# A change to a kernel

A Trainium2 kernel in Tile. Each change is traced through the code before it is run; then its result is given, and at the end why.

## The inputs

From the reference program:

~~~python
D_MODEL = 1024
BATCH = 1
SEQ = 1024
DEPTH = 2
N_A_LAYERS = DEPTH // 2
N_B_LAYERS = DEPTH - N_A_LAYERS
HG_HEADS = 8
HG_DIM = D_MODEL // HG_HEADS
HG_CHUNK = 32
SW_Q_HEADS = 16
SW_KV_HEADS = 4
SW_HEAD_DIM = D_MODEL // SW_Q_HEADS
SW_GROUP = SW_Q_HEADS // SW_KV_HEADS
SW_WINDOW = 128
REL_BUCKETS = 32
REL_MAX_DIST = 128
FFN_DIM = 2816
CONV_WIDTH = 3
ALPHA = (2.0 * DEPTH) ** 0.25
BETA = (8.0 * DEPTH) ** -0.25
LN_EPS = 1e-5
RMS_EPS = 1e-6
kernel_name = "yoco_hgrn2_swa_sink_convffn"
_drawn_inputs = setup_inputs
def setup_inputs(seed: int = 0) -> dict:
    key = jax.random.key(seed)
    ks = jax.random.split(key, 24)
    D, F = D_MODEL, FFN_DIM
    kv_dim = SW_KV_HEADS * SW_HEAD_DIM
    nrm = jax.random.normal
    x = nrm(ks[0], (BATCH, SEQ, D), jnp.float32)
    hgrn_w_in = nrm(ks[1], (N_A_LAYERS, D, 4 * D), jnp.float32) * D ** -0.5
    hgrn_w_in = hgrn_w_in.at[..., 2 * D:3 * D].multiply(BETA)
    hgrn_lb_logits = nrm(ks[2], (N_A_LAYERS + 1, D), jnp.float32) * 0.5
    hgrn_gnorm_w = 1.0 + 0.02 * nrm(ks[3], (N_A_LAYERS, HG_DIM), jnp.float32)
    hgrn_w_out = nrm(ks[4], (N_A_LAYERS, D, D), jnp.float32) * D ** -0.5 * BETA
    swa_w_q = nrm(ks[5], (N_B_LAYERS, D, D), jnp.float32) * D ** -0.5
    swa_sinks = nrm(ks[6], (N_B_LAYERS, SW_Q_HEADS), jnp.float32) * 0.5
    swa_w_out = nrm(ks[7], (N_B_LAYERS, D, D), jnp.float32) * D ** -0.5 * BETA
    shared_w_kv = nrm(ks[8], (D, 2 * kv_dim), jnp.float32) * D ** -0.5
    shared_w_kv = shared_w_kv.at[:, kv_dim:].multiply(BETA)
    rel_bias = nrm(ks[9], (REL_BUCKETS, SW_Q_HEADS), jnp.float32) * 0.5
    ffn_w_in = nrm(ks[10], (DEPTH, D, 2 * F), jnp.float32) * D ** -0.5 * BETA
    ffn_conv_w = nrm(ks[11], (DEPTH, CONV_WIDTH, 2 * F), jnp.float32) * CONV_WIDTH ** -0.5
    ffn_conv_b = nrm(ks[12], (DEPTH, 2 * F), jnp.float32) * 0.02
    ffn_w_out = nrm(ks[13], (DEPTH, F, D), jnp.float32) * F ** -0.5 * BETA
    ln_mix_g = 1.0 + 0.02 * nrm(ks[14], (DEPTH, D), jnp.float32)
    ln_mix_b = 0.02 * nrm(ks[15], (DEPTH, D), jnp.float32)
    ln_ffn_g = 1.0 + 0.02 * nrm(ks[16], (DEPTH, D), jnp.float32)
    ln_ffn_b = 0.02 * nrm(ks[17], (DEPTH, D), jnp.float32)
    return {"x": x, "hgrn_w_in": hgrn_w_in, "hgrn_lb_logits": hgrn_lb_logits,
            "hgrn_gnorm_w": hgrn_gnorm_w, "hgrn_w_out": hgrn_w_out,
            "swa_w_q": swa_w_q, "swa_sinks": swa_sinks, "swa_w_out": swa_w_out,
            "shared_w_kv": shared_w_kv, "rel_bias": rel_bias,
            "ffn_w_in": ffn_w_in, "ffn_conv_w": ffn_conv_w, "ffn_conv_b": ffn_conv_b,
            "ffn_w_out": ffn_w_out, "ln_mix_g": ln_mix_g, "ln_mix_b": ln_mix_b,
            "ln_ffn_g": ln_ffn_g, "ln_ffn_b": ln_ffn_b}
def setup_inputs(seed=0):
    import zlib
    import numpy as np
    out = dict(_drawn_inputs(seed))
    spreads = {}
    factors = {'hgrn_lb_logits': 4.483,
     'hgrn_gnorm_w': 25.717,
     'swa_sinks': 37.944,
     'rel_bias': 4.733,
     'ffn_conv_b': 8.0}
    for name, (base, spread) in spreads.items():
        noise = np.random.default_rng([zlib.crc32(name.encode()), seed]).standard_normal(out[name].shape)
        drawn = base * np.exp(spread * noise) if base else spread * noise
        out[name] = __import__('jax').numpy.asarray(drawn.astype(out[name].dtype))
    for name, factor in factors.items():
        out[name] = (out[name] * factor).astype(out[name].dtype)
    return out
~~~

## The kernel

This version passes the check below. Parts that the changes do not touch are left out, as marked.

~~~python
from contextlib import ExitStack, nullcontext
import numpy as np
import concourse.bass as bass
import concourse.tile as tile
from concourse import mybir
from concourse._compat import with_exitstack
from concourse.masks import make_identity
F32 = mybir.dt.float32
F32R = mybir.dt.float32r
U8 = mybir.dt.uint8
AF = mybir.ActivationFunctionType
ALU = mybir.AluOpType
P = 128
S = 1024
D = 1024
NB = S // P
KC = D // P
NH = 8
FF = 2816
NF = FF // P
ALPHA = float(4.0 ** 0.25)
LN_EPS = 1e-5
RMS_EPS = 1e-6
NEG = -3.0e38
BUCKETS = (list(range(16)) + [16] * 3 + [17] * 2 + [18] * 3 + [19] * 3 + [20] * 4 + [21] * 4
# ... lines 26 to 46 left out
class Order:
    def __init__(self):
        self.t = 0.0
        self.chains = []
    def spawn(self, gen, delay=0.0):
        task = [self.t + delay, gen]
        self.chains.append(task)
        return task
    def step(self, task):
        try:
            wait = next(task[1])
            task[0] = self.t + wait
        except StopIteration:
            task[1] = None
            self.chains.remove(task)
    def tick(self):
        for task in sorted(self.chains, key=lambda k: k[0]):
            if task[0] <= self.t:
                self.step(task)
    def finish(self, tasks):
        for task in tasks:
            while task[1] is not None:
                self.step(task)
@with_exitstack
def trunk(ctx: ExitStack, tc: tile.TileContext, a: dict, out: bass.AP):
    nc = tc.nc
    PS = bass.MemoryType.PSUM
    od = Order()
    EN = mybir.EngineType
    cp = ctx.enter_context(tc.tile_pool(name="cp", bufs=1))
    sm = ctx.enter_context(tc.tile_pool(name="sm", bufs=2))
    mmp = ctx.enter_context(tc.tile_pool(name="mmp", bufs=4, space=PS))
    axp = ctx.enter_context(tc.tile_pool(name="axp", bufs=2, space=PS))
    drp = ctx.enter_context(tc.tile_pool(name="drp", bufs=1, space=bass.MemoryType.DRAM))
    T = cp.tile([P, 2, KC, S], F32R, name="T")
    Y = cp.tile([P, 8, D], F32, name="Y")
    HL = cp.tile([P, 12, 1024], F32R, name="HL")
    ident = cp.tile([P, P], F32, name="ident")
    nhalf = cp.tile([P, 1], F32, name="nhalf")
    par = cp.tile([P, 81], F32, name="par")
    cwt = cp.tile([P, 2, 4, 2 * NF], F32, name="cwt")
    lbt = cp.tile([P, 2, NH], F32, name="lbt")
    msk = cp.tile([P, 8, P], U8, name="msk")
    ones = cp.tile([P, P], F32R, name="ones")
    h2d = drp.tile([P, 8, D], F32, name="h2d")
    ynd = drp.tile([P, 8, D], F32, name="ynd")
    gd = drp.tile([P, NF, S], F32, name="gd")
    rbd = drp.tile([16, P, 2 * P], F32, name="rbd")
    bsd = [drp.tile([P, FF // 256, 2, D], F32, name=f"bsd{l}") for l in range(2)]
    def psmm():
        return mmp.tile([P, 512], F32, name="psmm")
    def psax():
        return axp.tile([P, 1024], F32, name="psax")
    def urgent():
        return tc.high_priority(offset=300)
    ring = {"hl": 4, "raw": 0}
    tail, place = {}, {}
    def raw_tail(pool):
        tail["raw"] = [pool.tile([P, 1024], F32, name=f"raw{i}") for i in range(3)]
    def hl_at(i):
        return HL[:, 2 * i:2 * i + 2, :]
    def load(loads):
        raw = tail["raw"][ring["raw"] % 3]
        ring["raw"] += 1
        for view, src in loads(raw):
            nc.sync.dma_start(view, src)
        return raw
    def low_part(lo, src, hi, eng):
        make = lambda e: e.tensor_tensor(lo, src, hi.bitcast(F32), op=ALU.subtract)
        if isinstance(eng, list):
            eng.append(lambda: make(nc.vector))
        else:
            return make(eng or nc.vector)
    def split_into(hl, raw, eng=None):
        nc.scalar.copy(hl[:, 0], raw)
        low_part(hl[:, 1], raw, hl[:, 0], eng)
        return hl
    def split_raw(raw, eng=None):
        ring["hl"] += 1
        return split_into(hl_at((ring["hl"] - 1) % 6), raw, eng)
    def unit(loads, eng=None):
        return split_raw(load(loads), eng)
    def col_unit(w, c0, eng=None):
        wv = w.rearrange("(kc p) c -> p kc c", p=P)
        hl = unit(lambda r: [(r.rearrange("p (k c) -> p k c", k=KC), wv[:, :, c0:c0 + P])], eng)
        return hl.rearrange("p h (k c) -> p h k c", k=KC)
    def mm3(ps, st, mv, start, stop, n=512):
        nc.tensor.matmul(ps, st(0), mv(0), start=start, stop=False)
        nc.tensor.matmul(ps, st(0), mv(1), start=False, stop=False)
        nc.tensor.matmul(ps, st(1), mv(0), start=False, stop=stop)
        od.t += 3 * n / 2365.0
    def mm32(ps, lhsT, rhs, start=True, stop=True, cost=0.218, **kw):
        nc.tensor.matmul(ps, lhsT, rhs, start=start, stop=stop, **kw)
        od.t += cost
    def tr(ps, src):
        nc.tensor.transpose(ps, src, ident)
        od.t += 0.109
    def proj_T(hl, half, ps):
        for kc in range(KC):
            mm3(ps, lambda i: hl[:, i, kc, :], lambda i: T[:, i, kc, half * 512:(half + 1) * 512],
                kc == 0, kc == KC - 1)
            od.tick()
    def proj_tok(us, tp, ps):
        for i in range(2):
            for kc in range(KC):
                mm3(ps[:, i * 256:(i + 1) * 256], lambda j: T[:, j, kc, (2 * tp + i) * P:(2 * tp + i + 1) * P],
                    lambda j: us[kc // 4][:, j, kc % 4, :], kc == 0, kc == KC - 1, n=256)
                od.tick()
    def split(hi, lo, src, eng=None):
        nc.scalar.copy(hi, src)
        return low_part(lo, src, hi, eng)
    def split_scaled(hi, lo, src, scale):
        nc.scalar.activation(hi, src, AF.Copy, scale=scale)
        nc.vector.scalar_tensor_tensor(lo, src, scale, hi.bitcast(F32), op0=ALU.mult, op1=ALU.subtract)
    half_stats = {}
    def ln_half(tb, i):
        if tb not in half_stats:
            half_stats[tb] = sm.tile([P, 2, 6], F32, name="st", bufs=8)
        nc.vector.bn_stats(half_stats[tb][:, i, :], Y[:, tb, i * 512:(i + 1) * 512])
    def ln_stats(tb):
        st = half_stats.pop(tb)
        mv = sm.tile([P, 2], F32, name="mv")
        rs = sm.tile([P, 1], F32, name="rs")
        nc.vector.bn_aggr(mv, st)
        nc.vector.tensor_scalar(rs, mv[:, 1:2], 1.0, LN_EPS, op0=ALU.mult, op1=ALU.add)
        nc.gpsimd.tensor_tensor(rs, rs, nhalf, op=ALU.pow)
        return mv, rs
    def ln_normal(tb, on_scalar=False):
        y = Y[:, tb, :]
        mv, rs = ln_stats(tb)
        if on_scalar:
            ms = sm.tile([P, 1], F32, name="ms")
            nc.gpsimd.tensor_scalar(ms, mv[:, 0:1], -1.0, None, op0=ALU.mult)
            nc.gpsimd.tensor_tensor(ms, ms, rs, op=ALU.mult)
            nc.scalar.activation(y, y, AF.Identity, bias=ms, scale=rs)
            return
        for q in range(2):
            yq = y[:, q * 512:(q + 1) * 512]
            nc.vector.tensor_scalar(yq, yq, mv[:, 0:1], rs, op0=ALU.subtract, op1=ALU.mult)
    def ln_turn(tb, hf, gcol, bcol, banks, on_vector=0, halves=range(2)):
        for q in halves:
            ps = banks(q)
# ... lines 189 to 198 left out
    def ln_mid(tb, gcol, bcol):
        ln_normal(tb)
        yield 11.0 if tb < 4 else 9.0
        hf = place["hf"](tb)
        for q in range(2):
            ln_turn(tb, hf, gcol, bcol, lambda _: psax()[:, :512], 2, (q,))
            if q == 0:
                yield 1.2
        ts = slice(tb * P, (tb + 1) * P)
        split(T[:, 0, :, ts], T[:, 1, :, ts], hf)
    def ln_rows(tbs, rows, wait, spill):
        for tb in tbs:
            for h in range(2):
                y = Y[:, tb, h * 512:(h + 1) * 512]
                nc.vector.tensor_tensor(y, y, rows[0][h], op=ALU.mult)
                nc.gpsimd.tensor_tensor(y, y, rows[1][h], op=ALU.add)
            nc.sync.dma_start(spill[:, tb, :], Y[:, tb, :])
            yield wait
    def ln_last(tb, rows):
        y = Y[:, tb, :]
        mv, rs = ln_stats(tb)
        n = 1 if tb < NB - 1 else 2
        parts = [slice(h * D // n, (h + 1) * D // n) for h in range(n)]
        for hs in parts:
            nc.vector.scalar_tensor_tensor(y[:, hs], y[:, hs], mv[:, 0:1], rows[0][:, hs],
                                           op0=ALU.subtract, op1=ALU.mult)
        for hs in parts:
            nc.vector.scalar_tensor_tensor(y[:, hs], y[:, hs], rs, rows[1][:, hs], op0=ALU.mult, op1=ALU.add)
            nc.sync.dma_start(out[0, tb * P:(tb + 1) * P, hs], y[:, hs])
    def row_tiles(tiles, g, b):
        for r, v in zip(tiles, (g, b)):
            nc.sync.dma_start(r, bass.AP(tensor=v.tensor, offset=v.offset, ap=[[0, P], [1, D]]))
        return tiles
    def Y_to_T(h0, h1, t0, t1, eng=None):
        ts = slice(t0 * P, t1 * P)
        split(T[:, 0, h0:h1, ts], T[:, 1, h0:h1, ts], Y[:, h0:h1, ts], eng)
    def out_loads(rows, dh, kcs):
        return lambda r: [(r.rearrange("p (k c) -> p k c", c=512)[p0:p0 + n, i, :], src[:, dh * 512:(dh + 1) * 512])
                          for i, kc in enumerate(kcs) for p0, n, src in rows(kc)]
    def out_unit(rows, u, eng=None):
        hl = unit(out_loads(rows, 0, (2 * u, 2 * u + 1)), eng)
        return [hl[:, :, :512], hl[:, :, 512:]]
    def out_late(us, rows, u, TX):
        raw = load(out_loads(rows, 1, (2 * u, 2 * u + 1)))
        place = TX[:, u // 2].rearrange("p h k n -> p (h k n)")[:, u % 2 * 2048:(u % 2 + 1) * 2048]
        pair = place.rearrange("p (b h n) -> p h b n", b=2, h=2)
        split(pair[:, 0], pair[:, 1], raw.rearrange("p (b n) -> p b n", b=2))
        for b in range(2):
            us.append(place[:, b * 1024:(b + 1) * 1024].rearrange("p (h n) -> p h n", h=2))
    def out_part(ps, us, tb, kcs, first=0, last=KC - 1):
        for kc in kcs:
            mm3(ps, lambda j: T[:, j, kc, tb * P:(tb + 1) * P], lambda j: us[kc][:, j, :], kc == first, kc == last)
            od.tick()
# ... lines 252 to 255 left out
        for tb, ps in enumerate(begun):
# ... lines 257 to 280 left out
    sub, add = ALU.subtract, ALU.add
    tt = nc.vector.tensor_tensor
    def piece(j):
        t = HL[:, j, :] if j < 12 else tail["R"][:, j - 12, :]
        return t.rearrange("p (h n) -> p h n", h=2)
    class Up:
        def __init__(self, l, pool, rx):
            self.l, self.rx = l, rx
            self.wv = a["ffn_w_in"][l].rearrange("(kc p) c -> p kc c", p=P)
            self.TX = pool.tile([P, 3, 2, 4, 512], F32R, name="TX")
            self.W, self.raw, self.pieces = {}, {}, 0
        def ln(self, tb, gcol, bcol):
# ... lines 293 to 316 left out
            split(self.TX[:, :2, 0, :, ts], self.TX[:, :2, 1, :, ts], pair)
        def weights(self, fc):
            self.weight_load(fc)
            self.weight_sums(fc)
# ... lines 321 to 337 left out
        def weight_sums(self, fc):
            blocks, r1, r2 = self.raw.pop(fc)
            b11, b21, b12, b22 = r1[:, 0], r1[:, 1], r2[:, 0], r2[:, 1]
            ws = self.W[fc]
            split(ws[6][:, :512], ws[6][:, 512:], b22)
            tt(b11, b12, b11, op=sub)
            tt(b12, b22, b12, op=sub)
            tt(b22, b22, b11, op=sub)
            tt(b21, b21, b22, op=sub)
            split(blocks(1, 0), blocks(1, 1), r1)
            split(blocks(2, 0), blocks(2, 1), r2)
        def product(self, p, fc, ps):
            TX = self.TX
# ... lines 351 to 427 left out
    class Down:
        H = NF // 2
        ORDER = [1, 2, 5, 6, 7, 3, 4]
        def __init__(self, l, raw):
            self.last = l == 1
            self.w, self.sums, self.tasks, self.ahead = a["ffn_w_out"][l], bsd[l], [], []
            self.raw = list(raw)
        def begin(self, pool, banks):
            self.banks = banks
            self.R = pool.tile([P, 2, self.H, 512], F32, name="R")
            n = len(self.ahead) % 3
            self.raw = self.raw[:3 - n] + [pool.tile([P, 1024], F32, name="rd")] + self.raw[3 - n:]
        def block_a(self, dst, k, ar, ac):
            nc.sync.dma_start(dst, gd[:, ac * self.H + k, ar * 512:(ar + 1) * 512])
        def block_b(self, dst, k, br, bc):
            f0 = (br * self.H + k) * P
            nc.sync.dma_start(dst, self.w[f0:f0 + P, bc * 512:(bc + 1) * 512])
        def sum_b(self, dst, k, t):
            i, j = {1: (0, 0), 3: (0, 1), 4: (1, 0), 2: (1, 1)}[t]
            nc.sync.dma_start(dst, self.sums[:, k, i, j * 512:(j + 1) * 512])
        def operands(self, i, k):
            p = self.ORDER[i]
            R = self.R[:, :, k, :] if i > 1 else None
# ... lines 451 to 477 left out
            else:
                self.block_a(x[:, 0], k, 1, 1)
                self.sum_b(x[:, 1], k, 4)
            slots = {3: [10, 11, 12, 13, 14, 2, 7, 8, 9, 0, 1], 4: [6, 3, 4, 5, 2, 0, 1, 6, 3, 4, 5]}
            j = slots[p][k] if p in slots and not self.last else (i * self.H + k) % 15
            j = (j + 4) % 7 if j < 7 else j
            if j < 6:
# ... lines 485 to 492 left out
        def evacuate(self, p, tb, ps, ln):
            lo, hi = [Y[:, t, :].rearrange("p (h n) -> p h n", h=2) for t in (tb, tb + 4)]
            both = ps.unsqueeze(1).to_broadcast([P, 2, 512])
            if p == 1:
                for y in (lo, hi):
                    nc.vector.scalar_tensor_tensor(y, y, ALPHA, both, op0=ALU.mult, op1=ALU.add)
            elif p in (6, 7):
                tt(hi, hi, both, op=add)
            for y in {2: [lo[:, 0]], 5: [lo[:, 1], hi[:, 1]], 6: [lo[:, 1]], 3: [lo[:, 1]], 4: [hi[:, 0]]}.get(p, []):
                tt(y, y, ps, op=add)
            if p in (2, 3, 4, 7):
                ln_half(tb if p in (2, 3) else tb + 4, 0 if p in (2, 4) else 1)
            if p in (3, 4):
                task = ln(tb if p == 3 else tb + 4, self)
                if task is not None:
                    self.tasks.append(od.spawn(task))
        def product(self, i, ln):
            p, H = self.ORDER[i], self.H
            banks = self.banks[i % 2]
            hls, late = dict(enumerate(self.ahead)) if i == 0 else {}, H - (4 if p == 4 or self.last and p == 3 else 5)
            if self.last and p == 4:
                late = 0
            held = []
            steps = [(k, tb) for k in range(late) for tb in range(4)]
            for k, tb in steps + [(k, tb) for tb in range(4) for k in range(late, H)]:
                if k not in hls:
                    hls[k] = self.operands(i, k)
                hl = hls[k]
# ... lines 521 to 523 left out
                if k == H - 1:
                    if i < 2:
                        self.later.append(lambda p=p, tb=tb: self.evacuate(p, tb, banks[tb], ln))
                    elif self.last and p == 3:
                        held.append(tb)
                        if tb > 1:
                            self.evacuate(p, held.pop(0), banks[tb - 2], ln)
# ... lines 531 to 535 left out
        def run(self, mid_rows, end_rows, ln):
            self.later = []
            rows = row_tiles([self.free_rows(3 + j) for j in range(2)], *mid_rows)
            def shift(tb, r, op):
                if r is rows[0]:
                    nc.sync.dma_start(Y[:, tb, :], ynd[:, tb, :])
                tt(Y[:, tb, :], Y[:, tb, :], r, op=op)
            for tb in (0, 4, 1, 5, 2, 6, 3, 7):
                for r, op in zip(rows, (ALU.mult, add)):
                    self.later.append(lambda tb=tb, r=r, op=op: shift(tb, r, op))
            for i in range(7):
                for n, _ in enumerate(self.product(i, ln)):
                    if n % 4 == 3 and 44 * i + n > 8 and self.later:
                        self.later.pop(0)()
                    if i == 5 and n == 20 and end_rows is not None:
                        row_tiles([self.free_rows(j) for j in range(2)], *end_rows)
            return self.tasks
        def free_rows(self, j):
            return self.R[:, 0, 2 * j:2 * j + 2, :].rearrange("p a n -> p (a n)")
    x = a["x"][0]
    w_in = a["hgrn_w_in"][0]
    w_iv = w_in.rearrange("(kc p) c -> p kc c", p=P)
    hgrn_pool = tc.tile_pool(name="hp", bufs=1, reuse_waits="tile")
    with tc.tile_pool(name="t", bufs=1, reuse_waits="tile") as raws, hgrn_pool as hp:
        raw_tail(raws)
        def ig_load(h, u):
            return load(lambda r: [(r.rearrange("p (k g c) -> p k g c", k=4, g=2)[:, :, g, :],
                                    w_iv[:, 4 * u:4 * u + 4, (2 + g) * D + h * P:(2 + g) * D + (h + 1) * P])
                                   for g in range(2)])
        def ig_split(raw, eng=None):
            return split_raw(raw, eng).rearrange("p h (k c) -> p h k c", k=4)
        VG = {}
        def ig_block(h, us, tp):
            if tp == 0:
                VG[h] = (hp.tile([P, NB, P], F32, name="V"), hp.tile([P, NB, P], F32, name="G"))
            V, G = VG[h]
            ps = psmm()
            proj_tok(us, tp, ps)
            pv = ps.rearrange("p (t g c) -> p t g c", t=2, g=2)
            ts = slice(2 * tp, 2 * tp + 2)
            nc.scalar.copy(V[:, ts, :], pv[:, :, 0, :])
            nc.scalar.activation(G[:, ts, :], pv[:, :, 1, :], AF.Sigmoid)
            return nc.vector.tensor_tensor(G[:, ts, :], G[:, ts, :], pv[:, :, 1, :], op=ALU.mult)
        nc.gpsimd.memset(nhalf, -0.5)
        make_identity(nc, ident)
        one = hp.tile([P, P], F32, name="one")
        nc.gpsimd.memset(one, 1.0)
        nc.gpsimd.tensor_copy(ones, one)
        A = hp.tile([P, NB, P], F32, name="A")
        nc.gpsimd.memset(A, 0.0)
        with tc.tile_pool(name="ep", bufs=1, reuse_waits="tile") as ep:
            pr = ep.tile([81, P], F32, name="pr")
            def x_load(tb):
                nc.sync.dma_start(Y[:, tb, :], x[tb * P:(tb + 1) * P, :])
            def x_block(tb):
                ps = psax()
                for kc in range(KC):
                    tr(ps[:, kc * P:(kc + 1) * P], Y[:, tb, kc * P:(kc + 1) * P])
                ts = slice(tb * P, (tb + 1) * P)
                split(T[:, 0, :, ts], T[:, 1, :, ts], ps.rearrange("p (k t) -> p k t", k=KC))
            def x_pair(tb):
                yield 0.0
                x_block(tb)
                yield 0.5
                x_block(tb + 1)
            warm = sm.tile([P, 1], F32, name="warm")
            nc.scalar.copy(warm, nhalf)
            with tc.manual_schedule(engines={EN.PE, EN.SP, EN.Activation, EN.DVE}):
                x_load(0)
                raw0 = ig_load(0, 0)
                x_load(1)
                raw1 = ig_load(0, 1)
                for tb in range(2, 4):
                    x_load(tb)
                us = [ig_split(raw0, nc.gpsimd)]
                x_block(0)
                x_block(1)
                us.append(ig_split(raw1))
                ahead = od.spawn(x_pair(2), 2.0)
                ig_block(0, us, 0)
                od.finish([ahead])
                for i, n in enumerate(("hgrn_lb_logits", "ln_mix_g", "ln_mix_b", "ln_ffn_g", "ln_ffn_b")):
                    nc.sync.dma_start(pr[16 * i:16 * (i + 1), :], a[n].rearrange("r (k p) -> (r k) p", p=P))
                nc.sync.dma_start(pr[80:81, :], a["hgrn_gnorm_w"])
                for tb in range(4, NB):
                    x_load(tb)
            for tp in range(1, NB // 2 - 1):
                ahead = od.spawn(x_pair(2 * tp + 2), 2.0)
                ig_block(0, us, tp)
                od.finish([ahead])
            mf = hp.tile([P, 8, P], F32, name="kd")
            nc.sync.dma_start(mf, a["masks"])
            nc.vector.tensor_copy(msk, mf)
            ps = psmm()
            nc.tensor.transpose(ps[:, :81], pr, ident[:81, :81])
            nc.vector.tensor_copy(par, ps[:, :81])
            lm = ep.tile([P, NH], F32, name="lm")
            le = ep.tile([P, 2, NH], F32, name="le")
# ... lines 634 to 636 left out
            nc.scalar.activation(le, le, AF.Exp)
            nc.vector.tensor_tensor(lm, le[:, 0, :], le[:, 1, :], op=ALU.add)
            nc.vector.reciprocal(lm, lm)
            nc.vector.tensor_tensor(lbt[:, 0, :], le[:, 0, :], lm, op=ALU.mult)
            nc.vector.tensor_scalar(lbt[:, 1, :], lbt[:, 0, :], -1.0, 1.0, op0=ALU.mult, op1=ALU.add)
            ig_block(0, us, NB // 2 - 1)
        def conv_params():
            yield 30.0
            for l in range(2):
                for k in range(2):
                    cr = hp.tile([88, P], F32, name="cr", bufs=2)
                    for j in range(2):
                        q = 2 * k + j
                        src = a["ffn_conv_w"][l, q] if q < 3 else a["ffn_conv_b"][l]
                        nc.scalar.dma_start(cr[44 * j:44 * (j + 1), :], src.rearrange("(c p) -> c p", p=P))
                    ps = psmm()
                    nc.tensor.transpose(ps[:, :88], cr, ident[:88, :88])
                    nc.vector.tensor_copy(cwt[:, l, 2 * k:2 * k + 2, :],
                                          ps[:, :88].rearrange("p (a b) -> p a b", a=2))
                    yield 0.0
            rb = hp.tile([32, 16], F32, name="rb")
            nc.scalar.dma_start(rb, a["rel_bias"])
            oh = hp.tile([32, 2 * P], F32, name="oh")
            nc.scalar.dma_start(oh, a["onehot"])
            yield 0.0
            ps = psmm()
            nc.tensor.matmul(ps[:16, :2 * P], rb, oh, start=True, stop=True)
            rl = hp.tile([16, 2 * P], F32, name="rl")
            nc.vector.tensor_copy(rl, ps[:16, :2 * P])
            nc.scalar.dma_start(rbd, rl.unsqueeze(1).to_broadcast([16, P, 2 * P]))
        params = od.spawn(conv_params())
        def qf_units(h):
            return [col_unit(w_in, g * D + h * P) for g in range(2)]
        def qf(h, hq, hf):
            qs = hp.tile([P, S], F32, name="qs")
            fg = hp.tile([P, S], F32, name="fg")
            kp = hp.tile([P, S], F32, name="kp")
            for half in range(2):
                ts = slice(half * 512, (half + 1) * 512)
                ps = psmm()
                proj_T(hf, half, ps)
                nc.scalar.activation(fg[:, ts], ps, AF.Sigmoid)
                nc.vector.tensor_scalar(fg[:, ts], fg[:, ts], lbt[:, 1, h:h + 1], lbt[:, 0, h:h + 1],
                                        op0=ALU.mult, op1=ALU.add)
                nc.vector.tensor_scalar(kp[:, ts], fg[:, ts], -1.0, 1.0, op0=ALU.mult, op1=ALU.add)
                ps = psmm()
                proj_T(hq, half, ps)
                nc.scalar.activation(qs[:, ts], ps, AF.Sigmoid)
                last = nc.vector.tensor_tensor(qs[:, ts], qs[:, ts], ps, op=ALU.mult)
            return qs, fg, kp, last
        def recur(h, qs, fg, kp):
            qp = hp.tile([P, S], F32, name="qp")
            tot = hp.tile([P, S], F32, name="tot")
            def products(raw, name):
                hl = hp.tile([P, 2, raw.shape[1]], F32R, name=name)
                split(hl[:, 0, :], hl[:, 1, :], raw)
                return hl
            def column_sums(hl):
                ps = psax()
                n = hl.shape[2] // 512
                for j in range(n):
                    for k in range(2):
                        mm32(ps[:, j * 512:(j + 1) * 512], ones, hl[:, k, j * 512:(j + 1) * 512], k == 0, k == 1, 0.217)
                return ps
            def place(dst, mask, src):
                nc.vector.copy_predicated(dst, mask.unsqueeze(1).to_broadcast(list(dst.shape)), src)
            def scores(mi):
                ps = psax()
                for c in range(NB):
                    cs = slice(c * P, (c + 1) * P)
                    mm32(ps[:, cs], kp[:, cs], qp[:, cs])
                return lambda: place(A, msk[:, mi, :], ps.rearrange("p (c t) -> p c t", c=NB))
            level = [fg, 0]
            def update(i):
                m = 1 << i
                nb = S // (2 * m)
                Tm, off = level
                qv = qp.rearrange("p (b u m) -> p b u m", u=2, m=m)
                kv = kp.rearrange("p (b u m) -> p b u m", u=2, m=m)
                tv = Tm[:, off:off + 2 * nb].rearrange("p (b u) -> p b u", u=2)
                nc.vector.tensor_tensor(qv[:, :, 1, :], qv[:, :, 1, :],
                                        tv[:, :, 0:1].to_broadcast([P, nb, m]), op=ALU.mult)
                nc.gpsimd.tensor_tensor(kv[:, :, 0, :], kv[:, :, 0, :],
                                        tv[:, :, 1:2].to_broadcast([P, nb, m]), op=ALU.mult)
                noff = 0 if i == 0 else off + 2 * nb
                nc.vector.tensor_tensor(tot[:, noff:noff + nb], tv[:, :, 0], tv[:, :, 1], op=ALU.mult)
                level[:] = tot, noff
            yield 0.0
            r0 = hp.tile([P, S], F32, name="St")
            nc.gpsimd.tensor_tensor(r0, qs, kp, op=ALU.mult)
            p0 = products(r0, "p0")
            nc.vector.tensor_tensor(qp, qs, fg, op=ALU.mult)
            r1 = hp.tile([P, S // 2], F32, name="kd")
            nc.vector.tensor_tensor(r1, kp[:, 0::2], qp[:, 1::2], op=ALU.mult)
            p1 = products(r1, "p1")
            update(0)
            r2 = hp.tile([P, 2, S // 4, 2], F32, name="og")
            for j in range(2):
                nc.vector.tensor_tensor(r2[:, j], kp[:, j::4].unsqueeze(2).to_broadcast([P, S // 4, 2]),
                                        qp.rearrange("p (b u) -> p b u", u=4)[:, :, 2:], op=ALU.mult)
            yield 8.0 if h == NH - 1 else 5.0
            ps = column_sums(p0)
            place(A, msk[:, 0, :], ps.rearrange("p (c t) -> p c t", c=NB))
            ps = column_sums(p1)
            place(A[:, :, 1::2], msk[:, 1, 1::2], ps[:, :512].rearrange("p (c t) -> p c t", c=NB))
            p2 = products(r2.rearrange("p j b u -> p (j b u)"), "p0")
            update(1)
            yield 3.0
            ps = column_sums(p2)
# ... lines 746 to 749 left out
            for i in range(2, 7):
# ... lines 751 to 753 left out
                else:
                    ps = psax()
                    pv = ps.rearrange("p (c t) -> p c t", c=NB)
                    for c in range(NB):
                        for b in range(P // (2 * m)):
                            o = 2 * m * b
                            mm32(ps[o:o + m, c * P + o + m:c * P + o + 2 * m],
                                 kp[:, c * P + o:c * P + o + m],
                                 qp[:, c * P + o + m:c * P + o + 2 * m], cost=0.056 * m / 32,
                                 tile_position=(0, o))
                    def put():
                        for b in range(P // (2 * m)):
                            o = 2 * m * b
                            nc.scalar.copy(A[o:o + m, :, o + m:o + 2 * m], pv[o:o + m, :, o + m:o + 2 * m])
                update(i)
                put()
                yield 2.2
            off = level[1]
            ps = psax()
            for c in range(NB):
                cs = slice(c * P, (c + 1) * P)
                tr(ps[:, cs], kp[:, cs])
            kd = hp.tile([P, S], F32, name="kd")
            nc.scalar.copy(kd, ps)
            yield 2.2
            V, G = VG[h]
# ... lines 780 to 783 left out
            St = hp.tile([P, NB, P], F32, name="St")
            for c in range(NB - 1):
# ... lines 786 to 788 left out
                else:
                    nc.vector.scalar_tensor_tensor(St[:, c + 1, :], St[:, c, :], tot[:, off + c:off + c + 1], pc,
                                                   op0=ALU.mult, op1=ALU.add)
            yield 2.6
            ps = psax()
# ... lines 794 to 798 left out
            og = hp.tile([P, NB, P], F32, name="og")
            ss = sm.tile([P, NB], F32, name="ss")
            pv = ps.rearrange("p (c t) -> p c t", c=NB)
            for c in range(NB):
                nc.scalar.activation(og[:, c, :], pv[:, c, :], AF.Square, accum_out=ss[:, c:c + 1])
            nc.gpsimd.tensor_scalar(ss, ss, 1.0 / P, RMS_EPS, op0=ALU.mult, op1=ALU.add)
            nc.gpsimd.tensor_tensor(ss, ss, nhalf.to_broadcast([P, NB]), op=ALU.pow)
            nc.vector.tensor_tensor(og, pv, G, op=ALU.mult)
            nc.vector.tensor_tensor(og, og, ss.unsqueeze(2).to_broadcast([P, NB, P]), op=ALU.mult)
            values_done[0] = h
            yield 8.0
            ps = psax()
            for c in range(NB):
                tr(ps[:, c * P:(c + 1) * P], og[:, c, :])
            if h < NH - 1:
                nc.scalar.activation(Y[:, h, :], ps, AF.Copy, scale=par[:, 80:81])
            else:
                for t in range(0, NB, 2):
                    ts = slice(t * P, (t + 2) * P)
                    split_scaled(T[:, 0, h, ts], T[:, 1, h, ts], ps[:, ts], par[:, 80:81])
        pairs = FF // 256
        loads_at = {i: i for i in range(20)} | {22: 20, 25: 21}
        stage_no = [-1]
        def sum_rows(i):
            j = 4 + 2 * (i % 2) if i < 20 else 6
            return Y[:, j:j + 2, :]
        def sums_begin():
            stage_no[0] += 1
            i = loads_at.get(stage_no[0] - 2)
            if i is not None:
                nc.sync.dma_start(bsd[i // pairs][:, i % pairs, :, :], sum_rows(i))
            i = loads_at.get(stage_no[0])
            if i is not None:
                for r in range(2):
                    row = (r * pairs + i % pairs) * P
                    nc.sync.dma_start(sum_rows(i)[:, r, :], a["ffn_w_out"][i // pairs][row:row + P, :])
        def sums_end(last):
            i = loads_at.get(stage_no[0] - 1)
            if i is not None:
                blocks = sum_rows(i).rearrange("p a (b n) -> p a b n", b=2)
                (b11, b12), (b21, b22) = [(blocks[:, r, 0], blocks[:, r, 1]) for r in range(2)]
                with tc.issue_after(last.ins):
                    tt(b11, b12, b11, op=sub)
                    tt(b12, b22, b12, op=sub)
                    tt(b22, b22, b11, op=sub)
                    tt(b21, b21, b22, op=sub)
        values_done = [-1]
        lead = [0, 3, 2, 2, 2, 2, 1, 1]
        with tc.manual_schedule(engines={EN.PE, EN.SP}):
            *q, _ = qf(0, *qf_units(0))
            qfs = qf_units(1)
            task = od.spawn(recur(0, *q))
            for h in range(1, NH):
                *nq, last = qf(h, *qfs)
                us = [ig_split(ig_load(h, u)) for u in range(2)]
                if h < NH - 1:
                    qfs = qf_units(h + 1)
                sums_begin()
                sums_end(last)
                for tp in range(NB // 2):
                    if tp == lead[h]:
                        od.finish([task])
                        task = od.spawn(recur(h, *nq))
                    sums_begin()
                    sums_end(ig_block(h, us, tp))
        od.finish([params])
        wo = a["hgrn_w_out"][0]
        rows1 = lambda k: [(0, P, wo[k * P:(k + 1) * P, :])]
        for half in range(2):
            for h in range(0, NH - 1, 2):
                Y_to_T(h, min(h + 2, NH - 1), 4 * half, 4 * half + 4)
        us = []
        for u in range(4):
            us += out_unit(rows1, u)
        begun = []
        for tb in range(4):
            begun.append(psmm())
            out_part(begun[tb], us, tb, range(KC - 1))
        while values_done[0] < NH - 1:
            od.step(task)
        ps = psax()
        for tb in range(4, 6):
            begun.append(ps[:, (tb - 4) * 512:(tb - 3) * 512])
            out_part(begun[tb], us, tb, range(KC - 1))
        od.finish([task])
    def ffn(l, begun, us, rows, resid, gcol, bcol, end_rows, ln):
        with tc.tile_pool(name=f"t{l}", bufs=1, reuse_waits="tile") as pool:
            tail["R"] = pool.tile([P, 3, 1024], F32R, name="HT")
            tail["raw"] = [pool.tile([P, 1024], F32, name=f"rx{i}") for i in range(3)]
            down = Down(l, tail["raw"])
            with tc.tile_pool(name=f"u{l}", bufs=1, reuse_waits="tile") as pu:
                up = Up(l, pu, tail["raw"])
                lns = out_proj(us, begun, rows, resid, up, lambda tb: up.ln(tb, gcol, bcol))
                up.run(lns, down)
            with tc.tile_pool(name=f"d{l}", bufs=1, reuse_waits="tile") as pd:
                down.begin(pd, up.pairs)
                place["hf"] = lambda tb: down.free_rows(2 + tb % 2).rearrange("p (k t) -> p k t", k=KC)
                return down.run((a["ln_mix_g"][l], a["ln_mix_b"][l]), end_rows, ln)
    def ln_next(tb, down):
        return ln_mid(tb, 48, 64)
    lns = ffn(0, begun, us, rows1, lambda tb: x[tb * P:(tb + 1) * P, :], 16, 32, None, ln_next)
    with (tc.tile_pool(name="ta", bufs=1, reuse_waits="tile") as raws,
          tc.tile_pool(name="at", bufs=1, reuse_waits="tile") as at):
        raw_tail(raws)
        Kh = at.tile([P, 2, 2, S], F32R, name="Kh")
        tri = at.tile([P, 2, P], F32, name="tri")
        nc.scalar.dma_start(tri, a["tri"])
        sk = at.tile([P, 16], F32, name="sk")
        nc.scalar.dma_start(sk, bass.AP(tensor=a["swa_sinks"].tensor, offset=0, ap=[[0, P], [1, 16]]))
        place["hf"] = lambda tb: at.tile([P, KC, P], F32, name="q", bufs=3)
        rows = []
        for v in (a["ln_ffn_g"][0], a["ln_ffn_b"][0]):
            rows.append([at.tile([P, 512], F32, name="X", bufs=4) for _ in range(2)])
            for h in range(2):
                nc.sync.dma_start(rows[-1][h], bass.AP(tensor=v.tensor, offset=v.offset + h * 512,
                                                       ap=[[0, P], [1, 512]]))
        wkv = a["shared_w_kv"]
        wkvv = wkv.rearrange("(kc p) c -> p kc c", p=P)
        Kl = at.tile([P, 2, S], F32R, name="Kl")
        Vt = at.tile([P, NB, 256], F32, name="Vt")
        khl, uv = [], []
        for c in range(2):
            hl = split_into(hl_at(4 + c), load(lambda r: [(r.rearrange("p (k c) -> p k c", k=KC),
                                                       wkvv[:, :, c * P:(c + 1) * P])]))
            khl.append(hl.rearrange("p h (k c) -> p h k c", k=KC))
        for u in range(2):
            hl = split_into(hl_at(u), load(lambda r: [(r.rearrange("p (k c) -> p k c", k=4),
                                                           wkvv[:, 4 * u:4 * u + 4, 256:512])]))
            uv.append(hl.rearrange("p h (k c) -> p h k c", k=4))
        def k_part(half):
            ts = slice(half * 512, (half + 1) * 512)
            for c in range(2):
                ps = psmm()
                proj_T(khl[c], half, ps)
                for e in range(2):
                    es, os = slice(64 * e, 64 * e + 64), slice(64 - 64 * e, 128 - 64 * e)
                    hi = Kh[es, c, e, ts]
                    nc.scalar.copy(hi, ps[es])
                    nc.vector.tensor_tensor(Kl[es, c, ts], ps[es], hi.bitcast(F32), op=ALU.subtract)
                    nc.scalar.copy(Kh[os, c, e, ts], ps[es])
        nsk = at.tile([P, 16], F32, name="nsk")
        nc.gpsimd.tensor_scalar(nsk, sk, -1.0, None, op0=ALU.mult)
        def v_part(tp):
            ps = psmm()
            proj_tok(uv, tp, ps)
            nc.scalar.copy(Vt[:, 2 * tp:2 * tp + 2, :], ps.rearrange("p (a b) -> p a b", a=2))
        wq = a["swa_w_q"][0].rearrange("(kc p) (h e) -> p kc h e", p=P, e=64)
        W0 = at.tile([P, 2, 4, P], F32, name="W0")
        bfs = {}
        def bias_load(c):
            pp, r = divmod(c, 4)
            bfs[c] = at.tile([P, 2, P], F32, name="bf", bufs=3)
            nc.sync.dma_start(bfs[c], bass.AP(tensor=rbd.tensor, offset=rbd.offset + (8 * pp + r) * 2 * P * P + P - 1,
                                              ap=[[2 * P - 1, P], [8 * P * P, 2], [1, P]]))
        lows = []
        def q_unit(c):
            bias_load(c)
            pp, r = divmod(c, 4)
            ring["hl"] = (2, 3, 4, 5, 0, 1, 4, 5)[c]
            hl = unit(lambda t: [(t.rearrange("p (k g e) -> p k g e", k=KC, g=2)[:, :, g, :],
                                  wq[:, :, 8 * pp + 4 * g + r, :]) for g in range(2)], lows)
            return hl.rearrange("p h (k c) -> p h k c", k=KC)
        def q_proj(hl):
            qs, done = [], []
            yield qs, done
            for half in range(2):
                q = at.tile([P, 2, 512], F32R, name="q", bufs=3)
                qs.append(q)
                ps = psmm()
                for kc in range(KC):
# ... lines 969 to 975 left out
        def q_split(q, ps):
            for e in range(2):
                es, os = slice(64 * e, 64 * e + 64), slice(64 - 64 * e, 128 - 64 * e)
                nc.scalar.activation(q[es, e, :], ps[es], AF.Copy, scale=0.125)
                nc.vector.scalar_tensor_tensor(q[os, e, :], ps[es], 0.125, q[es, e, :].bitcast(F32),
                                               op0=ALU.mult, op1=ALU.subtract)
        def attend(c, bp, q):
# ... lines 983 to 994 left out
            X = at.tile([P, 2, 2, P], F32, name="X", bufs=4)
# ... lines 996 to 1007 left out
            nm = sm.tile([P, 2, 2], F32, name="nm")
            se = sm.tile([P, 2, 2], F32, name="se")
            dn = sm.tile([P, 2, 2], F32, name="dn")
# ... lines 1011 to 1029 left out
            W = W0 if bp % 2 else Y[:, NB - 1, :].rearrange("p (k g s) -> p k g s", k=2, g=4)
# ... lines 1031 to 1050 left out
        def rows2(k):
            pp, r = divmod(k, 4)
            return [(64 * e, 64, wo2[(8 * pp + 4 * e + r) * 64:(8 * pp + 4 * e + r + 1) * 64, :]) for e in range(2)]
# ... lines 1054 to 1073 left out
        def make_lows():
            while lows:
                lows.pop(0)()
        flight = []
        with tc.manual_schedule(engines={EN.PE, EN.Activation, EN.DVE, EN.Pool}):
# ... lines 1079 to 1098 left out
            nc.scalar.activation(sm.tile([P, 1], F32, name="warm"), nhalf, AF.Exp)
# ... lines 1100 to 1155 left out
    def ln_end(tb, down):
        ln_last(tb, [down.free_rows(j) for j in range(2)])
    ffn(1, begun, us, rows2, lambda tb: h2d[:, tb, :], 24, 40, (a["ln_ffn_g"][1], a["ln_ffn_b"][1]), ln_end)
_INS = ["x", "hgrn_w_in", "hgrn_lb_logits", "hgrn_gnorm_w", "hgrn_w_out", "swa_w_q", "swa_sinks", "swa_w_out",
        "shared_w_kv", "rel_bias", "ffn_w_in", "ffn_conv_w", "ffn_conv_b", "ffn_w_out",
        "ln_mix_g", "ln_mix_b", "ln_ffn_g", "ln_ffn_b"]
def build(arrays):
    import concourse.bacc as bacc
    nc = bacc.Bacc("TRN2", target_bir_lowering=False, num_devices=1, dynamic_dma_scratch_size=1024)
    aps = {n: nc.dram_tensor(f"in_{n}_dram", v.shape, mybir.dt.from_np(v.dtype), kind="ExternalInput").ap()
           for n, v in arrays.items()}
    out = nc.dram_tensor("out_0_dram", (1, S, D), F32, kind="ExternalOutput").ap()
    with tile.TileContext(nc) as tc, tc.manual_schedule(engines={mybir.EngineType.PE}):
        trunk(tc, aps, out)
    return nc
def kernel(**inputs):
    from concourse.bass_utils import run_bass_kernel_spmd
    arrays = {n: np.ascontiguousarray(inputs[n]) for n in _INS}
    arrays.update(constant_arrays())
    nc = build(arrays)
    r = run_bass_kernel_spmd(nc, [{f"in_{n}_dram": v for n, v in arrays.items()}], core_ids=[0])
    return r.results[0]["out_0_dram"]
~~~

## The check

Each version is built for the chip and then run in the instruction-level simulator with its race detector on. The run must end, and the outputs must be finite and agree with the reference within bounds. A version can fail by a data race, a semaphore race, a deadlock, NaN or inf, wrong values, a read of memory that it has not written, or a refusal by the build. The simulator fills memory that was never written with NaN and refuses most reads of bytes that still belong to an earlier tile. Tile gives a tile its slot at its first write; tiles of one tag take their slots in the order in which the code first writes them, while other ready work may be reordered; a deadlock over slots is found when the kernel is built. The race detector takes semaphore waits and drains, with what follows from them, as order. Queue order serves between TensorE's matmuls and transposes, except in the row-tile case below; on another engine it does not order a compute instruction's write after an earlier compute instruction's read, whatever the distance. It also counts as data races, when nothing orders them, two engines on one PSUM bank and 32-partition quadrant, reads included; two matmuls from different row tiles of one tiling mode into one bank and quadrant; and two Pool instructions in which different Q7 cores both read or both write the same 16 partitions, the cores being counted from each operand's start partition. A wait on an engine's compute instruction covers its earlier compute instructions. Most reads of SBUF or PSUM bytes last written under another tensor's name are refused, padding included.

## Change 1, to the kernel above

~~~diff
--- before.py
+++ after.py
@@ -574,8 +574,8 @@
             pv = ps.rearrange("p (t g c) -> p t g c", t=2, g=2)
             ts = slice(2 * tp, 2 * tp + 2)
             nc.scalar.copy(V[:, ts, :], pv[:, :, 0, :])
-            nc.scalar.activation(G[:, ts, :], pv[:, :, 1, :], AF.Sigmoid)
-            return nc.vector.tensor_tensor(G[:, ts, :], G[:, ts, :], pv[:, :, 1, :], op=ALU.mult)
+            act = nc.scalar.activation(G[:, ts, :], pv[:, :, 1, :], AF.Sigmoid)
+            return act, nc.vector.tensor_tensor(G[:, ts, :], G[:, ts, :], pv[:, :, 1, :], op=ALU.mult)
         nc.gpsimd.memset(nhalf, -0.5)
         make_identity(nc, ident)
         one = hp.tile([P, P], F32, name="one")
@@ -665,25 +665,28 @@
             nc.vector.tensor_copy(rl, ps[:16, :2 * P])
             nc.scalar.dma_start(rbd, rl.unsqueeze(1).to_broadcast([16, P, 2 * P]))
         params = od.spawn(conv_params())
-        def qf_units(h):
-            return [col_unit(w_in, g * D + h * P) for g in range(2)]
-        def qf(h, hq, hf):
+        def qf_load(h, g):
+            wv = w_in.rearrange("(kc p) c -> p kc c", p=P)
+            c0 = g * D + h * P
+            return load(lambda r: [(r.rearrange("p (k c) -> p k c", k=KC), wv[:, :, c0:c0 + P])])
+        def qf_split(raw):
+            return split_raw(raw).rearrange("p h (k c) -> p h k c", k=KC)
+        def qf(h, weights):
             qs = hp.tile([P, S], F32, name="qs")
             fg = hp.tile([P, S], F32, name="fg")
             kp = hp.tile([P, S], F32, name="kp")
             for half in range(2):
                 ts = slice(half * 512, (half + 1) * 512)
                 ps = psmm()
-                proj_T(hf, half, ps)
+                proj_T(weights["f"], half, ps)
                 nc.scalar.activation(fg[:, ts], ps, AF.Sigmoid)
-                nc.vector.tensor_scalar(fg[:, ts], fg[:, ts], lbt[:, 1, h:h + 1], lbt[:, 0, h:h + 1],
-                                        op0=ALU.mult, op1=ALU.add)
-                nc.vector.tensor_scalar(kp[:, ts], fg[:, ts], -1.0, 1.0, op0=ALU.mult, op1=ALU.add)
+                nc.scalar.activation(fg[:, ts], fg[:, ts], AF.Identity, bias=lbt[:, 0, h:h + 1], scale=lbt[:, 1, h:h + 1])
+                yield nc.scalar.activation(kp[:, ts], fg[:, ts], AF.Identity, bias=one[:, 0:1], scale=-1.0), None
                 ps = psmm()
-                proj_T(hq, half, ps)
-                nc.scalar.activation(qs[:, ts], ps, AF.Sigmoid)
-                last = nc.vector.tensor_tensor(qs[:, ts], qs[:, ts], ps, op=ALU.mult)
-            return qs, fg, kp, last
+                proj_T(weights["q"], half, ps)
+                act = nc.scalar.activation(qs[:, ts], ps, AF.Sigmoid)
+                yield act, nc.vector.tensor_tensor(qs[:, ts], qs[:, ts], ps, op=ALU.mult)
+            weights["out"] = qs, fg, kp
         def recur(h, qs, fg, kp):
             qp = hp.tile([P, S], F32, name="qp")
             tot = hp.tile([P, S], F32, name="tot")
@@ -723,7 +726,7 @@
                 level[:] = tot, noff
             yield 0.0
             r0 = hp.tile([P, S], F32, name="St")
-            nc.gpsimd.tensor_tensor(r0, qs, kp, op=ALU.mult)
+            nc.vector.tensor_tensor(r0, qs, kp, op=ALU.mult)
             p0 = products(r0, "p0")
             nc.vector.tensor_tensor(qp, qs, fg, op=ALU.mult)
             r1 = hp.tile([P, S // 2], F32, name="kd")
@@ -817,27 +820,34 @@
                     ts = slice(t * P, (t + 2) * P)
                     split_scaled(T[:, 0, h, ts], T[:, 1, h, ts], ps[:, ts], par[:, 80:81])
         pairs = FF // 256
-        loads_at = {i: i for i in range(20)} | {22: 20, 25: 21}
-        stage_no = [-1]
-        def sum_rows(i):
-            j = 4 + 2 * (i % 2) if i < 20 else 6
-            return Y[:, j:j + 2, :]
-        def sums_begin():
-            stage_no[0] += 1
-            i = loads_at.get(stage_no[0] - 2)
-            if i is not None:
-                nc.sync.dma_start(bsd[i // pairs][:, i % pairs, :, :], sum_rows(i))
-            i = loads_at.get(stage_no[0])
-            if i is not None:
+        loads_at = {}
+        for r, slots in ((2, range(0, 17, 4)), (4, range(1, 30, 4)), (6, range(2, 35, 4))):
+            for n in slots:
+                loads_at[n] = r
+        units = {n: i for i, n in enumerate(sorted(loads_at))}
+        slot_no = [-1]
+        anchor = {}
+        def slot_begin():
+            slot_no[0] += 1
+            n = slot_no[0] - 3
+            if n in units:
+                i = units[n]
+                nc.sync.dma_start(bsd[i // pairs][:, i % pairs, :, :], Y[:, loads_at[n]:loads_at[n] + 2, :])
+            n = slot_no[0]
+            if n in units:
+                i = units[n]
                 for r in range(2):
                     row = (r * pairs + i % pairs) * P
-                    nc.sync.dma_start(sum_rows(i)[:, r, :], a["ffn_w_out"][i // pairs][row:row + P, :])
-        def sums_end(last):
-            i = loads_at.get(stage_no[0] - 1)
-            if i is not None:
-                blocks = sum_rows(i).rearrange("p a (b n) -> p a b n", b=2)
-                (b11, b12), (b21, b22) = [(blocks[:, r, 0], blocks[:, r, 1]) for r in range(2)]
-                with tc.issue_after(last.ins):
+                    nc.sync.dma_start(Y[:, loads_at[n] + r, :], a["ffn_w_out"][i // pairs][row:row + P, :])
+        def slot_end(act, dve, *makes):
+            anchor["act"], anchor["dve"] = act, dve or anchor["dve"]
+            with tc.issue_after(anchor["act"].ins), tc.issue_after(anchor["dve"].ins):
+                for make in makes:
+                    make()
+                n = slot_no[0] - 2
+                if n in units:
+                    blocks = Y[:, loads_at[n]:loads_at[n] + 2, :].rearrange("p a (b n) -> p a b n", b=2)
+                    (b11, b12), (b21, b22) = [(blocks[:, r, 0], blocks[:, r, 1]) for r in range(2)]
                     tt(b11, b12, b11, op=sub)
                     tt(b12, b22, b12, op=sub)
                     tt(b22, b22, b11, op=sub)
@@ -845,22 +855,33 @@
         values_done = [-1]
         lead = [0, 3, 2, 2, 2, 2, 1, 1]
         with tc.manual_schedule(engines={EN.PE, EN.SP}):
-            *q, _ = qf(0, *qf_units(0))
-            qfs = qf_units(1)
-            task = od.spawn(recur(0, *q))
+            w = {g: qf_split(qf_load(0, k)) for k, g in enumerate("qf")}
+            for _, anchor["dve"] in qf(0, w):
+                pass
+            task = od.spawn(recur(0, *w["out"]))
+            w = {g: qf_split(qf_load(1, k)) for k, g in enumerate("qf")}
             for h in range(1, NH):
-                *nq, last = qf(h, *qfs)
-                us = [ig_split(ig_load(h, u)) for u in range(2)]
+                us, nw = [], {}
+                raws = [ig_load(h, u) for u in range(2)]
+                make_ig = [lambda u=u: us.append(ig_split(raws[u])) for u in range(2)]
+                steps = qf(h, w)
+                for make in ((), make_ig[:1], make_ig[1:], ()):
+                    slot_begin()
+                    slot_end(*next(steps), *make)
+                for _ in steps:
+                    pass
                 if h < NH - 1:
-                    qfs = qf_units(h + 1)
-                sums_begin()
-                sums_end(last)
+                    nraw = {g: qf_load(h + 1, k) for k, g in ((1, "f"), (0, "q"))}
+                    make_w = [lambda g=g: nw.update({g: qf_split(nraw[g])}) for g in "fq"]
+                else:
+                    make_w = []
                 for tp in range(NB // 2):
                     if tp == lead[h]:
                         od.finish([task])
-                        task = od.spawn(recur(h, *nq))
-                    sums_begin()
-                    sums_end(ig_block(h, us, tp))
+                        task = od.spawn(recur(h, *w["out"]))
+                    slot_begin()
+                    slot_end(*ig_block(h, us, tp), *(make_w[tp - 1:tp] if tp else ()))
+                w = nw
         od.finish([params])
         wo = a["hgrn_w_out"][0]
         rows1 = lambda k: [(0, P, wo[k * P:(k + 1) * P, :])]
~~~

### Trace

1. Hunks, in order.
 - `ig_block` now also returns its Sigmoid instruction.
 - `qf_units` becomes `qf_load` (SP DMA into the three-deep `raw` ring) and `qf_split` (`HL` ring of 6).
 - `qf` becomes a generator with four yields. `fg` and `kp` (tags in `hp`, one slot each) are now scaled on ScalarE, with biases `lbt` and `one[:, 0:1]`.
 - `r0` in `recur` moves from Pool to DVE.
 - Staging uses `Y` rows 2-3, 4-5 and 6-7 with a new `loads_at`. `slot_begin` stores unit n at slot n+3. `slot_end` runs splits and block sums under two `issue_after` contexts.
 - The head loop has 8 slots per head. It calls the splits through `make_ig` and `make_w`.

2. New operands. `one` is a [P, P] F32 tile in `hp`, filled by `nc.gpsimd.memset(one, 1.0)` before any use. `lbt[:, 0, h:h + 1]` and `lbt[:, 1, h:h + 1]` are [P, 1] F32 tiles written before the head loop. The Trainium skill (ScalarE: Activation LUTs) states `func(scale * in + bias)` with [128,1] pointer operands, so the values are lb + (1-lb)f for `fg` and 1-`fg` for `kp`, as before. Legal and equal.

3. Generator protocol. `for _, anchor["dve"] in qf(0, w)` ends with the DVE multiply stored. For each h, four `next(steps)` match the four yields (f and q for two halves), and `for _ in steps` sets `w["out"]` before the first spawn. On f yields `dve` is None and the old DVE anchor stays. `make_w[tp - 1:tp]` gives f at tp=1 and q at tp=2. For h=7 the list is empty. Closed.

4. Rings. `raw` for a head takes r, r+1 (ig), r+2 (f), r (q, after ig0 was split), and the next head takes r+1 and r+2. Each earlier split precedes the reload in code. `HL`: h=0 ig in 4,5; qf(0) in 0,1; qf(1) in 2,3; ig(1) in 4,5; qf(2) in 0,1; ig(2) in 2,3; qf(3) in 4,5. Each overwritten pair has had its last matmul traced. Closed.

5. Do the staging rows hold 22 units? `range(0,17,4)` gives 5, `range(1,30,4)` gives 8, `range(2,35,4)` gives 9, so 22 = 2*11. Load at n, sums at n+2, store at n+3, next load at n+4.
 - Could `Y[:, 2, :]` be overwritten by `recur(2)` before the store at slot 19? `recur(2)` is spawned at h=2, tp=2, slot 14.
 - Its printed waits sum to at least 5+3+5*2.2+2.2+2.6+8 = 31.8. Slots 14 to 18 supply 5*5.196 = 26.0 of other work, and its own matmul cost does not count towards its waits. The store comes first.
 - Rows 4-5: last store at slot 32, `recur(4)` spawned at slot 30, same argument. Rows 6-7: store at 37, `recur(6)` spawned at 45. Closed.

6. What do the `issue_after` edges hold back? `slot_end(*next(steps), *make)` with `((), make_ig[:1], make_ig[1:], ())`: ig0 is split in the second slot, ig1 in the third. The third yield is the f yield of half 1, so `act` is
 `nc.scalar.activation(kp[:, ts], fg[:, ts], AF.Identity, bias=one[:, 0:1], scale=-1.0)`.
 The split of ig1 starts with `nc.scalar.copy(hl[:, 0], raw)` on ScalarE, so it may issue only after the write of `kp(h)`, second half.

7. What does that write of `kp(h)` wait for? `kp = hp.tile([P, S], F32, name="kp")` has one slot, because `hp` has `bufs=1`. The first write of `kp(1)` needs every access of `kp(0)` to have finished. The last is `tr(ps[:, cs], kp[:, cs])` in `recur(0)`, on TensorE. Before the change nothing that TensorE needed was held behind a `kp` write: the ig splits carried no anchor and the sums were anchored only to the `qs` multiply.

8. Where is that transpose in TensorE's order, which is the code order (`manual_schedule(engines={EN.PE, EN.SP})`)? Times of other work since the spawn of `recur(0)`: each `proj_T` tick is 3*512/2365 = 0.6495, and h=1 starts with 32 such ticks.
 - Tick 1: first step, to `yield 0.0`. Tick 2 (1.299): `r0`, `p0`, `p1`, `update(0)`, then yield 5.0, due 6.299.
 - Tick 10 (6.495): column sums, `update(1)`, yield 3.0, due 9.495.
 - Tick 15 (9.743): column sums of `p2` and i=2, yield 2.2. Lines 746-749 and 751-753 are left out; a yield there could only delay what follows.
 - 2.2 takes four ticks (2.598): i=3 at tick 19, i=4 at 23, i=5 at 27, i=6 at 31.
 - The transposes need 2.2 more after tick 31. Tick 32 gives 0.65. Then `ig_block(1, us, 0)` starts, with `n=256`, 0.3247 per tick. After four ticks the total is 1.948, too little. After five it is 2.273, enough.

9. Which matmuls precede that fifth tick? `proj_tok` calls `mm3` before `od.tick()`, so kc = 0, 1, 2, 3, 4 are all traced first. At kc=4 the moving operand is `us[kc // 4]` = `us[1]`, the split of ig1. Could `od.finish([task])` bring the transpose forward? For h=1 it is called at `tp == lead[1]` = 3, later. `params` adds nothing to `od.t`.

10. The circle at h=1:
 - TensorE's matmul kc=4 waits for `us[1]`.
 - The ScalarE copy of `us[1]` is placed after the write of `kp(1)`.
 - The write of `kp(1)` waits for the slot of `kp(0)`.
 - That slot waits for `tr(kp(0))` on TensorE, which is queued behind matmul kc=4.
 More yields in the left-out lines would only move the transpose later. The copy cannot go ahead of `kp(1)`, because a NoSync edge fixes its place on ScalarE.

11. Other heads. h=2: `recur(1)` is spawned at slot 7; its transposes come about 23 later, near slot 11.4, before `ig_block(2, us, 0)` at slot 12. h=3: spawned at slot 14, needed by slot 20. Later heads have 6 or 7 slots. Only h=1 has four, since `recur(0)` starts at its very beginning.

12. Remaining: moving `r0` to DVE is legal and has tracked dependencies. The sums are anchored to DVE multiplies that do not need `kp`.

13. Weighing. Rings, staging rows and operand values close. The slot cycle of steps 6 to 10 does not depend on scheduling choices, because TensorE is in code order and the anchor is explicit. What remains open is whether two nested `issue_after` contexts both take effect; the code plainly intends both, one per engine. The forecast is a deadlock over the `kp` slot, found when the kernel is built.

Verdict before the run: it deadlocks (chance of passing: 17 in 100).

### Result

The version deadlocked.

~~~text
DeadlockException: Deadlock detected!
Tile kp_587 (needed by I-634, InstActivation from kernel.py::684) is waiting for a slot of tag 'kp' (without tag= or offset=, a tile's tag is its name) of pool 'hp' (bufs=1); all of that tag's slots are held by kp_462.
Tile tot_1117 (needed by I-1134, InstTensorTensor from kernel.py::725) is waiting for a slot of tag 'tot' (without tag= or offset=, a tile's tag is its name) of pool 'hp' (bufs=1); all of that tag's slots are held by tot_593.
Tile qp_1116 (needed by I-1126, InstTensorTensor from kernel.py::731) is waiting for a slot of tag 'qp' (without tag= or offset=, a tile's tag is its name) of pool 'hp' (bufs=1); all of that tag's slots are held by qp_592.
If the tiles on a line above must be live at the same time, raise bufs= for their tag or give some of them another tag.
  line 1196, in kernel: nc = build(arrays)
  line 1189, in build: with tile.TileContext(nc) as tc, tc.manual_schedule(engines={mybir.EngineType.PE}):
~~~

## Trying a fix

Steps 6 to 10 found it. `kp_587` is head 1's tile, refused at the line 684 activation because `kp_462`, head 0's, holds the slot; `tot_1117` and `qp_1116` wait downstream. The `us[1]` split must keep an anchor free of `kp`: slot four has the `qs` Sigmoid.

~~~diff
--- before.py
+++ after.py
@@ -866,5 +866,5 @@
                 make_ig = [lambda u=u: us.append(ig_split(raws[u])) for u in range(2)]
                 steps = qf(h, w)
-                for make in ((), make_ig[:1], make_ig[1:], ()):
+                for make in ((), make_ig[:1], (), make_ig[1:]):
                     slot_begin()
                     slot_end(*next(steps), *make)
~~~

The second ig split now follows the second-half `qs` Sigmoid and multiply, which need only head 0's early `qs` reads. Splits still come as ig0, ig1, so both rings keep their order, and the raw tile is read before its next load is traced. The `G` anchors hold only later weights and sums, not matmuls that the pending recurrence needs. No space is added. The left-out lines and a second fault behind the deadlock are the remaining risks. Chance of passing: 83 in 100.

The patched version passed the check.

The pass confirms that moving the `us[1]` split to the fourth slot cures the fault: its ScalarE anchor no longer needs the `kp` slot. The patched version was not run on a chip. Nothing of the change is undone, but this split must now follow the second-half `qs` Sigmoid and multiply. Yielding the `fg` Identity as anchor, with the `kp` write after it, is another place to mend. The run tests neither that nor each edge of the nested `issue_after` contexts.

## Why change 1 failed

The rule comes from Tile and the message: a one-slot tag gives its slot to the next tile only after the old tile's last access. Work anchored behind the new tile's write inherits that wait, so no matmul queued ahead of that last access may need such work. Before the change `kp` was written on DVE and the ig splits had no anchor, so nothing closed the circle.

On a chip. The build stops while the instructions are being ordered, so no program exists and nothing reaches a chip.

The trace in hindsight. The forecast was right. Steps 6 to 10 decided it, and the recount agrees: i=2 to i=6 at ticks 15, 19, 23, 27 and 31, then 0.6495 + 4*0.3247 = 1.948 against 2.2, so the transpose follows the fifth `mm3`.

Step 7 is false in "the sums were anchored only to the `qs` multiply": the old code also had `sums_end(ig_block(h, us, tp))`, anchored to the `G` multiply, four of the five stages per head. The cycle does not depend on this.

Step 8 leaned on left-out lines of `recur`, and said so. The deadlock, gone in the patched version once the `us[1]` split has another anchor, settles step 13's doubt as far as ScalarE: the outer `issue_after` took effect there. For DVE the runs settle nothing.

To carry over. When instructions are queued behind an anchor with `issue_after`, check whether the anchor writes, or depends on, a tile that must wait for an earlier tile's slot, as the next tile of a one-slot tag does. If so, find the earlier tile's last access and whether it sits, in a code-ordered queue, behind a consumer of the anchored work, or waits for one in another way.
